# A change to a kernel

A Trainium2 kernel in Tile. Each change is traced through the code before it is run; then its result is given, and at the end why.

## The inputs

From the reference program:

~~~python
D_MODEL = 1024
BATCH = 1
SEQ = 128
DEPTH = 1
DEC_BATCH = 1
DEC_SEQ = 512
PAST_LEN = 128
GRID_W = 64
N_FOURIER_GROUPS = 4
FOURIER_GROUP_W = 128
D_FOURIER = N_FOURIER_GROUPS * FOURIER_GROUP_W
N_HEADS = 4
DK_HEAD = 128
DV_HEAD = 256
DK_TOT = N_HEADS * DK_HEAD
DV_TOT = N_HEADS * DV_HEAD
GATE_RANK = 16
GATE_TEMP = 16.0
CHUNK = 32
D_FF = 2816
N_MOD = 9
RMS_EPS = 1e-6
POS_BASE = 10000.0
IN_COLS = D_FOURIER + 2 * DK_TOT + 2 * DV_TOT + 2 * GATE_RANK + 2 * D_MODEL
kernel_name = "hybrid_fnet_gla_macaron_dit_step"
_drawn_inputs = setup_inputs
def setup_inputs(seed: int = 0) -> dict:
    key = jax.random.key(seed)
    ks = jax.random.split(key, 32)
    L, D = DEPTH, D_MODEL
    def nrm(k, shape, scale):
        return jax.random.normal(k, shape, jnp.float32) * scale
    def gain(k, shape):
        return 1.0 + 0.02 * jax.random.normal(k, shape, jnp.float32)
    st_shape = (DEC_BATCH, L, N_HEADS, DK_HEAD, DV_HEAD)
    return {
        "x_prompt": nrm(ks[0], (BATCH, SEQ, D), 1.0),
        "x_sample": nrm(ks[1], (DEC_BATCH, DEC_SEQ, D), 1.0),
        "state_gla_fwd": nrm(ks[2], st_shape, 1.0),
        "state_gla_bwd": nrm(ks[3], st_shape, 1.0),
        "c": nrm(ks[4], (DEC_BATCH, D), 1.0),
        "c_ctx": nrm(ks[5], (D,), 1.0),
        "w_ada": nrm(ks[6], (L, D, N_MOD * D), D ** -0.5),
        "b_ada": nrm(ks[7], (L, N_MOD * D), 0.02),
        "norm_ffn1": gain(ks[8], (L, D)),
        "w_ffn1_gate": nrm(ks[9], (L, D, D_FF), D ** -0.5),
        "w_ffn1_up": nrm(ks[10], (L, D, D_FF), D ** -0.5),
        "w_ffn1_down": nrm(ks[11], (L, D_FF, D), D_FF ** -0.5),
        "norm_mix": gain(ks[12], (L, D)),
        "w_in": nrm(ks[13], (L, D, IN_COLS), D ** -0.5),
        "w_alpha_fwd": nrm(ks[14], (L, GATE_RANK, DK_TOT), GATE_RANK ** -0.5),
        "b_alpha_fwd": nrm(ks[15], (L, DK_TOT), 0.1),
        "w_alpha_bwd": nrm(ks[16], (L, GATE_RANK, DK_TOT), GATE_RANK ** -0.5),
        "b_alpha_bwd": nrm(ks[17], (L, DK_TOT), 0.1),
        "gla_norm": gain(ks[18], (L, DV_TOT)),
        "w_proj_fourier": nrm(ks[19], (L, D_FOURIER, D), D_FOURIER ** -0.5),
        "w_proj_gla": nrm(ks[20], (L, DV_TOT, D), DV_TOT ** -0.5),
        "w_out": nrm(ks[21], (L, D, D), D ** -0.5),
        "norm_ffn2": gain(ks[22], (L, D)),
        "w_ffn2_gate": nrm(ks[23], (L, D, D_FF), D ** -0.5),
        "w_ffn2_up": nrm(ks[24], (L, D, D_FF), D ** -0.5),
        "w_ffn2_down": nrm(ks[25], (L, D_FF, D), D_FF ** -0.5),
        "final_norm": gain(ks[26], (D,)),
    }
def setup_inputs(seed=0):
    import zlib
    import numpy as np
    out = dict(_drawn_inputs(seed))
    spreads = {}
    factors = {'state_gla_fwd': 58.955,
     'state_gla_bwd': 49.054,
     'norm_ffn1': 6.811,
     'norm_mix': 3.625,
     'gla_norm': 34.552,
     'norm_ffn2': 20.63,
     'final_norm': 7.837,
     'b_alpha_bwd': 2.691}
    for name, (base, spread) in spreads.items():
        noise = np.random.default_rng([zlib.crc32(name.encode()), seed]).standard_normal(out[name].shape)
        drawn = base * np.exp(spread * noise) if base else spread * noise
        out[name] = __import__('jax').numpy.asarray(drawn.astype(out[name].dtype))
    for name, factor in factors.items():
        out[name] = (out[name] * factor).astype(out[name].dtype)
    return out
~~~

## The kernel

This version passes the check below. Parts that the changes do not touch are left out, as marked.

~~~python
from contextlib import ExitStack
import concourse.bass as bass
import concourse.tile as tile
from concourse import mybir
from concourse._compat import with_exitstack
F32 = mybir.dt.float32
F32R = mybir.dt.float32r
U32 = mybir.dt.uint32
AF = mybir.ActivationFunctionType
ALU = mybir.AluOpType
P = 128
D = 1024
KD = 8
NL = 512
NC = 128
N = NL + NC
NH = N // 2
TT = N // P
DFF = 2816
H = 4
DV = 256
EPS = 1e-6
C_F, C_Q, C_K, C_V, C_R, C_A, C_G = 0, 512, 1024, 1536, 2560, 3584, 3616
NPAGES = 26
@with_exitstack
def trunk_kernel(ctx: ExitStack, tc: tile.TileContext, I, O):
    nc = tc.nc
    V, S, G, T, SP = nc.vector, nc.scalar, nc.gpsimd, nc.tensor, nc.sync
    const = ctx.enter_context(tc.tile_pool(name="const", bufs=1))
    pgs = ctx.enter_context(tc.tile_pool(name="pgs", bufs=NPAGES))
    wraw = ctx.enter_context(tc.tile_pool(name="wraw", bufs=2))
    wspl = ctx.enter_context(tc.tile_pool(name="wspl", bufs=4))
    small = ctx.enter_context(tc.tile_pool(name="small", bufs=2))
    psmm = ctx.enter_context(tc.tile_pool(name="psmm", bufs=2, space=bass.MemoryType.PSUM))
    pssc = ctx.enter_context(tc.tile_pool(name="pssc", bufs=1, space=bass.MemoryType.PSUM))
    pssm = ctx.enter_context(tc.tile_pool(name="pssm", bufs=2, space=bass.MemoryType.PSUM))
    dpool = ctx.enter_context(tc.tile_pool(name="dpool", bufs=1, space=bass.MemoryType.DRAM))
    uid = [0]
    def pin(start):
        last = {}
        for i in nc.cur_bb.bb.instructions[start:]:
            prev = last.get(i.engine)
            if prev is not None:
                tc.add_manual_dep(i, prev, mybir.DependencyInfo(mybir.DependencyClass.NoSync,
                                                                mybir.DependencyReason.DATA), reason="pin")
            last[i.engine] = i.name
    def mark():
        return len(nc.cur_bb.bb.instructions)
    def page(dt=F32):
        uid[0] += 1
        return pgs.tile([P, 2, N], dt, tag="pg", name=f"pg{uid[0]}")
    def mm_ps():
        uid[0] += 1
        return psmm.tile([P, 2, 512], F32, tag="mm", name=f"mm{uid[0]}")
    def sc_ps():
        uid[0] += 1
        return pssc.tile([P, 2, 512], F32, tag="sc", name=f"sc{uid[0]}")
    def sm_ps():
        uid[0] += 1
        return pssm.tile([P, 512], F32, tag="sm", name=f"sm{uid[0]}")
    def sm_tile(shape, tag, dt=F32):
        uid[0] += 1
        return small.tile(shape, dt, tag=tag, name=f"{tag}{uid[0]}")
    def load(w, r0, nk, c0, cols):
        uid[0] += 1
        raw = wraw.tile([P, 2048], F32, tag="wraw", name=f"wraw{uid[0]}")
        v = raw[:, 0:nk * cols].rearrange("p (k c) -> p k c", k=nk)
        SP.dma_start(out=v, in_=w[r0:r0 + nk * P, c0:c0 + cols].rearrange("(k p) c -> p k c", p=P))
        return v
    def split(hi, lo, src):
        S.activation(out=hi, in_=src, func=AF.Copy)
        V.tensor_tensor(out=lo, in0=src, in1=hi.bitcast(F32), op=ALU.subtract)
    def wsplit(src):
        nk, cols = src.shape[1], src.shape[2]
        uid[0] += 1
        t = wspl.tile([P, 2, 1152], F32R, tag="wspl", name=f"wspl{uid[0]}")
        hi = t[:, 0, 0:nk * cols].rearrange("p (k c) -> p k c", k=nk)
        lo = t[:, 1, 0:nk * cols].rearrange("p (k c) -> p k c", k=nk)
        split(hi, lo, src)
        return hi, lo
    def gemm_part(ps, w, acts, k, hf, nk):
        for ti, (a, b) in enumerate(((0, 0), (0, 1), (1, 0))):
            T.matmul(out=ps[:, hf, 0:NH], lhsT=w[a][:, k, :], rhs=acts[k][:, b, hf * NH:(hf + 1) * NH],
                     start=(k == 0 and ti == 0), stop=(k == nk - 1 and ti == 2))
    def gemm_w(ps, w, acts, hfs=(0, 1)):
        nk = len(acts)
        for k in range(nk):
            for ti, (a, b) in enumerate(((0, 0), (0, 1), (1, 0))):
                for hf in hfs:
                    T.matmul(out=ps[:, hf, 0:NH], lhsT=w[a][:, k, :], rhs=acts[k][:, b, hf * NH:(hf + 1) * NH],
                             start=(k == 0 and ti == 0), stop=(k == nk - 1 and ti == 2))
    def gemm_group(pss, ws, acts, hfs, hooks):
        nk = KD
        for k in range(nk):
            for ps, w in zip(pss, ws):
                for h in hfs:
                    gemm_part(ps, w, acts, k, h, nk)
            if k in hooks:
                hooks[k]()
    def ps_flat(ps):
        return ps[:, :, 0:NH]
    def halves(ap):
        return ap.rearrange("p (h n) -> p h n", h=2)
    SEGS = ((0, 0, 0, NH), (0, 1, NH, NL - NH), (1, 1, NL, NC))
    def ps_seg(ps, seg):
        _, hf, c0, n = seg
        o = c0 - hf * NH
        return ps[:, hf, o:o + n]
    def mm3(out, lhs, rhs, start=True, stop=True):
        T.matmul(out=out, lhsT=lhs[0], rhs=rhs[0], start=start, stop=False)
        T.matmul(out=out, lhsT=lhs[0], rhs=rhs[1], start=False, stop=False)
        T.matmul(out=out, lhsT=lhs[1], rhs=rhs[0], start=False, stop=stop)
    ident = const.tile([P, P + 1], F32, name="ident")
    SP.dma_start(out=ident, in_=I["k_id"])
    ones1 = ident[:, P:P + 1]
    ident = ident[:, 0:P]
    vec = page()
    rows = (("c", 8), ("c_ctx", 8), ("b_ada", 72), ("norm_ffn1", 8), ("norm_mix", 8), ("norm_ffn2", 8),
            ("b_alpha_fwd", 4), ("b_alpha_bwd", 4))
    vr = {}
    r = 0
    for name, n in rows:
        vr[name] = r
        r += n
    SP.dma_start(out=vec[0:r, 0, 0:P], in_=I["k_vecs"])
    ps = sm_ps()
    T.transpose(out=ps[:, 0:r], in_=vec[0:r, 0, 0:P], identity=ident[0:r, 0:r])
    vecT = const.tile([P, 128], F32, name="vecT")
    V.tensor_copy(vecT[:, 0:r], ps[:, 0:r])
    cs = const.tile([P, KD, 32], F32, name="cs")
    V.memset(cs, 0.0)
    S.activation(out=cs[:, :, 0:2].rearrange("p k r -> p r k"),
                 in_=vecT[:, 0:2 * KD].rearrange("p (r k) -> p r k", r=2), func=AF.Silu)
    negh = const.tile([P, 8], F32, name="negh")
    V.memset(negh, -0.5)
    eps = const.tile([P, 1], F32, name="eps")
    V.memset(eps, EPS)
    mod = const.tile([P, 9, KD, 2], F32, name="mod")
    def ada_load(i, t0=0, nt=KD):
        cols = nt * P
        kp = D // cols
        out = []
        for k0 in range(0, KD, kp):
            raw = page().rearrange("p a n -> p (a n)")[:, 0:D].rearrange("p (k c) -> p k c", k=kp)
            SP.dma_start(out=raw, in_=I["w_ada"][k0 * P:(k0 + kp) * P, i * D + t0 * P:i * D + t0 * P + cols]
                         .rearrange("(k p) c -> p k c", p=P))
            out += [raw[:, k, :] for k in range(kp)]
        return out
    def ada(i, raws, t0=0, nt=KD):
        ada_post(ada_mm(raws, nt), i, t0, nt)
    def ada_mm(raws, nt):
        ps = sm_ps()
        for k in range(KD):
            wv = raws[k].rearrange("p (t j c) -> p j t c", j=4, c=32)
            for j in range(4):
                T.matmul(out=ps[32 * j:32 * j + 32, 0:nt * 32].rearrange("p (t c) -> p t c", c=32),
                         lhsT=cs[:, k, :], rhs=wv[:, j], start=(k == 0), stop=(k == KD - 1), tile_position=(0, 32 * j))
        return ps
    def ada_post(ps, i, t0, nt):
        tmp = sm_tile([P, KD * 32], "junk")
        V.transpose(out=tmp[:, 0:nt * 32], in_=ps[:, 0:nt * 32])
        c0 = vr["b_ada"] + i * KD + t0
        V.tensor_tensor(out=mod[:, i, t0:t0 + nt, :], in0=tmp[:, 0:nt * 32].rearrange("p (t c) -> p t c", c=32)[:, :, 0:2],
                        in1=vecT[:, c0:c0 + nt].unsqueeze(2).broadcast_to([P, nt, 2]), op=ALU.add)
    gsc = {}
    def make_gsc(stage, norm, t0=0, nt=KD):
        if stage not in gsc:
            gsc[stage] = const.tile([P, KD, 2], F32, name=f"gsc{stage}")
        c0 = vr[norm] + t0
        g = vecT[:, c0:c0 + nt].unsqueeze(2).broadcast_to([P, nt, 2])
        V.scalar_tensor_tensor(out=gsc[stage][:, t0:t0 + nt], in0=mod[:, 3 * stage + 1, t0:t0 + nt], scalar=1.0, in1=g,
                               op0=ALU.add, op1=ALU.mult)
    pos = page()
# ... lines 174 to 177 left out
    X = [xpg[k // 2][:, k % 2, :] for k in range(KD)]
# ... lines 179 to 185 left out
    def tok_turn(t):
        ps = mm_ps().rearrange("p a (k n) -> p (a k) n", n=P)
        for k in range(KD):
            T.transpose(out=ps[:, k, :], in_=xin[t][:, k * P:(k + 1) * P], identity=ident)
        return ps
    def tok_load(t, ps):
        sq = xin[t].rearrange("p (k n) -> p k n", k=KD)
        for j in range(4):
            src = ps[:, 2 * j:2 * j + 2, :]
            dst = xpg[j][:, :, t * P:(t + 1) * P]
            if t == 4:
                S.activation(out=sq[:, 2 * j:2 * j + 2, :], in_=src, func=AF.Square)
            else:
                if j < 2:
# ... lines 200 to 202 left out
                V.tensor_tensor(out=dst.rearrange("p k (r c) -> p k r c", c=64),
                                in0=src.rearrange("p k (r c) -> p k r c", c=64), in1=pe, op=ALU.add)
                S.activation(out=sq[:, 2 * j:2 * j + 2, :], in_=dst, func=AF.Square)
        if t < 4:
            G.tensor_tensor(out=sq[:, 0:4], in0=sq[:, 0:4], in1=sq[:, 4:8], op=ALU.add)
    def tok_fold(t):
        sq = xin[t].rearrange("p (k n) -> p k n", k=KD)
        if t == 4:
            V.tensor_tensor(out=sq[:, 0:4], in0=sq[:, 0:4], in1=sq[:, 4:8], op=ALU.add)
        V.tensor_tensor(out=sq[:, 0:2], in0=sq[:, 0:2], in1=sq[:, 2:4], op=ALU.add)
        V.tensor_tensor(out=sq[:, 0], in0=sq[:, 0], in1=sq[:, 1], op=ALU.add)
    def tok_stats(ts):
        n = len(ts)
        ps = sm_ps()
        for i, t in enumerate(ts):
            sq = xin[t].rearrange("p (k n) -> p k n", k=KD)
            T.matmul(out=ps[:, i:i + 1], lhsT=sq[:, 0, :], rhs=ones1, start=True, stop=True)
        ms = sm_tile([P, 8], "ms")
        S.activation(out=ms[:, 0:n], in_=ps[:, 0:n], func=AF.Identity, scale=1.0 / D, bias=eps)
        rs = sm_tile([P, 8], "rs")
        G.tensor_tensor(out=rs[:, 0:n], in0=ms[:, 0:n], in1=negh[:, 0:n], op=ALU.pow)
        return rs
    def tok_widen(rs, n):
        rb = sm_tile([P, N], "g")[:, 0:n * P].rearrange("p (t c) -> p t c", t=n)
        V.tensor_copy(rb, rs[:, 0:n].unsqueeze(2).broadcast_to([P, n, P]))
        return rb
    def tok_spread(rb, n, dst):
        ps = sm_ps()
        for i in range(n):
            T.matmul(out=ps[:, i * P:(i + 1) * P], lhsT=rb[:, i, :], rhs=ident, start=True, stop=True)
        S.activation(out=dst, in_=ps[:, 0:n * P], func=AF.Copy)
    GB = 64
    NG = NH // GB
    HSEG = (((0, 0, NH),), ((0, NH, NL), (1, NL, N)))
    class Norm:
        def __init__(self, stage):
            self.stage = stage
            self.acc = page()
            self.hs = []
            self.rs = [None, None]
        def add(self, X, k, hf):
            a, b = hf * NH, (hf + 1) * NH
            if k == 0:
                S.activation(out=self.acc[:, 0, a:b], in_=X[k][:, a:b], func=AF.Square)
            else:
                sq = sm_tile([P, NH], "sqh")
                S.activation(out=sq, in_=X[k][:, a:b], func=AF.Square)
                V.tensor_tensor(out=self.acc[:, 0, a:b], in0=self.acc[:, 0, a:b], in1=sq, op=ALU.add)
        def stats(self, hf):
            a = hf * NH
            ps = sm_ps()
            for g in range(NG):
                T.matmul(out=ps[0:GB, g:g + 1], lhsT=self.acc[:, 0, a + g * GB:a + (g + 1) * GB], rhs=ones1,
                         start=True, stop=True)
            ms = sm_tile([P, 8], "ms")
            V.tensor_scalar(out=ms[0:GB, 0:NG], in0=ps[0:GB, 0:NG], scalar1=1.0 / D, scalar2=EPS,
                            op0=ALU.mult, op1=ALU.add)
            self.rs[hf] = sm_tile([P, 8], "rs")
            G.tensor_tensor(out=self.rs[hf][0:GB, 0:NG], in0=ms[0:GB, 0:NG], in1=negh[0:GB, 0:NG], op=ALU.pow)
        def spread(self, hf):
            rb = sm_tile([P, N], "t")[0:GB, 0:NG * P].rearrange("p (g c) -> p g c", g=NG)
            V.tensor_copy(rb, self.rs[hf][0:GB, 0:NG].unsqueeze(2).broadcast_to([GB, NG, P]))
            self.R = sm_ps()
            for g in range(NG):
                T.matmul(out=self.R[:, g * GB:(g + 1) * GB], lhsT=rb[:, g, :], rhs=ident[0:GB, 0:GB], start=True, stop=True)
        def apply(self, X, hf, ks=range(KD)):
            g, sh = gsc[self.stage], mod[:, 3 * self.stage]
            for k in ks:
                if len(self.hs) <= k:
                    self.hs.append(page(F32R))
                h = self.hs[k]
                t = sm_tile([P, NH], "hn")
                for r, a, b in HSEG[hf]:
                    o = a - hf * NH
                    V.scalar_tensor_tensor(out=t[:, o:o + b - a], in0=X[k][:, a:b], scalar=g[:, k, r:r + 1],
                                           in1=self.R[:, o:o + b - a], op0=ALU.mult, op1=ALU.mult)
                    S.activation(out=h[:, 0, a:b], in_=t[:, o:o + b - a], func=AF.Identity, bias=sh[:, k, r:r + 1])
                for r, a, b in HSEG[hf]:
                    o = a - hf * NH
                    V.scalar_tensor_tensor(out=h[:, 1, a:b], in0=t[:, o:o + b - a], scalar=sh[:, k, r:r + 1],
                                           in1=h[:, 0, a:b].bitcast(F32), op0=ALU.add, op1=ALU.subtract)
    def add_gated(ps, gate, X, k, hf):
        for r, a, b in HSEG[hf]:
            o = a - hf * NH
            V.scalar_tensor_tensor(out=X[k][:, a:b], in0=ps[:, hf, o:o + b - a], scalar=gate[:, k, r:r + 1],
                                   in1=X[k][:, a:b], op0=ALU.mult, op1=ALU.add)
    def halved(wd, r0, acts, gate, X, each, mid, cut=NH):
        nk = len(acts)
        for hf, c0, c1 in ((0, 0, cut), (1, cut, N)):
            for mp in range(4):
                rd = load(wd, r0, nk, mp * 256, 256)
                for m in range(2):
                    k = 2 * mp + m
                    w = wsplit(rd[:, :, m * P:(m + 1) * P])
                    ps = mm_ps()
                    for i in range(nk):
                        for ti, (a, b) in enumerate(((0, 0), (0, 1), (1, 0))):
                            T.matmul(out=ps[:, hf, 0:c1 - c0], lhsT=w[a][:, i, :], rhs=acts[i][:, b, c0:c1],
                                     start=(i == 0 and ti == 0), stop=(i == nk - 1 and ti == 2))
                    for r, a, b in ((0, c0, min(c1, NL)), (1, NL, c1)):
                        if a < b:
                            V.scalar_tensor_tensor(out=X[k][:, a:b], in0=ps[:, hf, a - c0:b - c0], scalar=gate[:, k, r:r + 1],
                                                   in1=X[k][:, a:b], op0=ALU.mult, op1=ALU.add)
                    each(k, hf)
                    if hf == 1 and k in mid:
                        mid[k]()
    def ffn(hs, wg, wu, wd, gate, X, entry, each, mid, fill=(), first=None, cut=NH):
        fill = list(fill)
        def finish(pg, pu, hid):
            g = sm_tile([P, N], "g")
            S.activation(out=halves(g), in_=ps_flat(pg), func=AF.Silu)
            t = sm_tile([P, N], "t")
            V.tensor_tensor(out=halves(t), in0=ps_flat(pu), in1=halves(g), op=ALU.mult)
            h = page(F32R)
            split(h[:, 0, :], h[:, 1, :], t)
            hid.append(h)
        for f0, nf in ((0, 8), (8, 8), (16, 6)):
            hid = []
            for fp in range(nf // 2):
                c0 = (f0 + 2 * fp) * P
                if f0 == 0 and fp == 0 and first:
                    w = first
                else:
                    rg = load(wg, 0, KD, c0, 256)
                    ru = load(wu, 0, KD, c0, 256)
                    w = [wsplit(raw[:, :, f * P:(f + 1) * P]) for f in range(2) for raw in (rg, ru)]
                if f0 == 0 and fp == 0:
                    p = [mm_ps(), mm_ps(), sc_ps()]
                    entry(p, w)
                    finish(p[0], p[1], hid)
                    pu = mm_ps()
                    gemm_w(pu, w[3], hs)
                    finish(p[2], pu, hid)
                else:
                    for f in range(2):
                        pg = mm_ps()
                        gemm_w(pg, w[2 * f], hs)
                        pu = mm_ps()
                        gemm_w(pu, w[2 * f + 1], hs)
                        finish(pg, pu, hid)
                if fill:
                    fill.pop(0)()
            if f0 == 16:
                halved(wd, f0 * P, hid, gate, X, each, mid, cut)
                continue
            for mp in range(4):
                rd = load(wd, f0 * P, nf, mp * 256, 256)
                for m in range(2):
                    w = wsplit(rd[:, :, m * P:(m + 1) * P])
                    pd = mm_ps()
                    gemm_w(pd, w, hid)
                    for hf in range(2):
                        add_gated(pd, gate, X, 2 * mp + m, hf)
    Rsb = page()
    LAG = (3, 1)
    chunks = ((0, 2), (2, 2), (4, 4))
    raws = [[ada_load(i, *chunks[0]) for i in (1, 0)]]
    strips = [load(I[w], 0, KD, 0, 256) for w in ("w_ffn1_gate", "w_ffn1_up")]
    raws += [[ada_load(i, *ch) for i in (1, 0)] for ch in chunks[1:]]
    hs1 = []
    def chunk_mod(ci):
        ada(1, raws[ci][0], *chunks[ci])
        make_gsc(0, "norm_ffn1", *chunks[ci])
        ada(0, raws[ci][1], *chunks[ci])
    def chunk_apply(ks):
        for k in ks:
            h = page(F32R)
            t = sm_tile([P, N], "t")
            for r, a, b in ((0, 0, NL), (1, NL, N)):
                sh = mod[:, 0, k, r:r + 1]
                V.scalar_tensor_tensor(out=t[:, a:b], in0=X[k][:, a:b], scalar=gsc[0][:, k, r:r + 1], in1=Rsb[:, 0, a:b],
                                       op0=ALU.mult, op1=ALU.mult)
                S.activation(out=h[:, 0, a:b], in_=t[:, a:b], func=AF.Identity, bias=sh)
            for r, a, b in ((0, 0, NL), (1, NL, N)):
                V.scalar_tensor_tensor(out=h[:, 1, a:b], in0=t[:, a:b], scalar=mod[:, 0, k, r:r + 1],
                                       in1=h[:, 0, a:b].bitcast(F32), op0=ALU.add, op1=ALU.subtract)
            hs1.append(h)
# ... lines 380 to 382 left out
    def strip_split(i):
        f, m = ((0, 0), (1, 0), (0, 1), (1, 1))[i]
        first[i] = wsplit(strips[f][:, :, m * P:(m + 1) * P])
    m0 = mark()
    for t in range(TT):
# ... lines 388 to 413 left out
        def a(ci, i):
            ada(i, raws[ci][1 - i], *chunks[ci])
            if i == 1:
                make_gsc(0, "norm_ffn1", *chunks[ci])
            else:
                chunk_apply(range(chunks[ci][0], sum(chunks[ci])))
        def g(k):
            for ps, w in zip(p, first):
                for hf in range(2):
                    gemm_part(ps, w, hs1, k, hf, KD)
        for k in range(KD):
            for ci in range(1, len(chunks)):
                for i, lag in ((1, LAG[0]), (0, LAG[1])):
                    if max(chunks[ci][0] - lag, 0) == k:
                        a(ci, i)
            g(k)
        pin(m0)
    hg = [const.tile([P, KD, 2], F32, name=f"hg{i}") for i in range(2)]
    def half_gate(t, i):
        V.tensor_scalar(out=t, in0=mod[:, i], scalar1=0.5, scalar2=None, op0=ALU.mult)
    def ada_fill(i):
        def f():
            ada(i, ada_load(i))
            if i == 2:
                half_gate(hg[0], 2)
            if i == 4:
                make_gsc(1, "norm_mix")
            if i == 7:
                make_gsc(2, "norm_ffn2")
            if i == 8:
                half_gate(hg[1], 8)
        return f
    nm2 = Norm(1)
    def norm_hooks(nm, X, hf, k1, k2):
        def f1():
            nm.stats(hf)
        def f2():
            nm.spread(hf)
            nm.apply(X, hf)
        return {k1: f1, k2: f2}
    ffn(hs1, I["w_ffn1_gate"], I["w_ffn1_up"], I["w_ffn1_down"], hg[0], X, group1,
        lambda k, hf: nm2.add(X, k, hf), norm_hooks(nm2, X, 0, 0, 1), [ada_fill(i) for i in (2, 4, 3, 5, 7, 6, 8)], first)
    h2 = nm2.hs
    mk = const.tile([P, 8, P], F32, name="mk")
    V.tensor_copy(mk[:, 0, 0:1], mod[:, 8, 0, 0:1])
    SP.dma_start(out=mk, in_=I["k_msk"])
    eye = mk[:, 0, :]
    masks = mk
    w_in = I["w_in"]
    glp = page()
    glan = glp.rearrange("p a n -> p (a n)")[:, 0:D]
    SP.dma_start(out=glan, in_=I["gla_norm"][0, :].partition_broadcast(P))
    alp = page(F32R)
    alrT = alp[0:112, 0, :]
    wal = alp[0:112, 1, 0:512]
    walr = page()[:, 0, 0:512]
    for d, name in enumerate(("w_alpha_fwd", "w_alpha_bwd")):
        for i in range(3):
            SP.dma_start(out=walr[64 * d + 16 * i:64 * d + 16 * i + 16, :], in_=I[name])
        a, b = 64 * d, 64 * d + 48
        S.activation(out=wal[a:b, :], in_=walr[a:b, :], func=AF.Copy)
        V.tensor_tensor(out=wal[b - 16:b, :], in0=walr[b - 16:b, :], in1=wal[b - 16:b, :].bitcast(F32), op=ALU.subtract)
    def tok_weights(c0, n):
        out = []
        for k0 in (0, 4):
            hi, lo = wsplit(load(w_in, k0 * P, 4, c0, n))
            out += [(hi[:, i, :], lo[:, i, :]) for i in range(4)]
        return out
    def tok_gemm(ps_out, w, t):
        for k in range(KD):
            for ti, (a, b) in enumerate(((0, 0), (0, 1), (1, 0))):
                T.matmul(out=ps_out, lhsT=h2[k][:, a, t * P:(t + 1) * P], rhs=w[k][b],
                         start=(k == 0 and ti == 0), stop=(k == KD - 1 and ti == 2))
    def tok_page():
        return page().rearrange("p a n -> p (a n)").rearrange("p (t c) -> p t c", t=TT)
    def gate_r(dst, src, hd):
        S.activation(out=dst, in_=src, func=AF.Silu)
        g = glan[:, hd * DV:(hd + 1) * DV].unsqueeze(1).broadcast_to([P, dst.shape[1], DV])
        V.tensor_tensor(out=dst, in0=dst, in1=g, op=ALU.mult)
    def proj_tok(w, n, each, ts):
        per = 512 // n
        ts = list(ts)
        ps, bank = None, 0
        while ts:
            if ps is None:
                ps, bank = (mm_ps() if len(ts) > per else sm_ps().unsqueeze(1)), 0
            now, ts = ts[:per], ts[per:]
            for i, t in enumerate(now):
                tok_gemm(ps[:, bank, i * n:(i + 1) * n], w, t)
            each(now[0], len(now), ps[:, bank, 0:len(now) * n].rearrange("p (t c) -> p t c", c=n))
            bank += 1
            if bank == ps.shape[1]:
                ps = None
    def qk_weights(hd):
        return [wsplit(load(w_in, 0, KD, c0 + hd * P, P)) for c0 in (C_Q, C_K)]
    def qk_out(pss):
        qk = page()
        for i, ps in enumerate(pss):
            S.activation(out=halves(qk[:, i, :]), in_=ps_flat(ps), func=AF.Copy, scale=QS if i == 0 else 1.0)
        return qk
    def proj_qk(hd):
        pss = []
        for w in qk_weights(hd):
            pss.append(mm_ps())
            gemm_w(pss[-1], w, h2)
        return qk_out(pss)
    def proj_v(hd):
        vt = tok_page()
        proj_tok(tok_weights(C_V + hd * DV, DV), DV,
                 lambda t, m, ps: V.tensor_copy(vt[:, t:t + m, :], ps), range(TT))
        return vt
    def proj_r(hd):
        gt = tok_page()
        proj_tok(tok_weights(C_R + hd * DV, DV), DV, lambda t, m, ps: gate_r(gt[:, t:t + m, :], ps, hd), range(TT))
        return gt
    QS = 2.0 * float(P) ** -0.5
    HL = H - 1
    g_last = tok_page()
    alr = sm_tile([P, TT, 128], "t")
    V.memset(alr[:, :, 48:64], 0.0)
    alr_d = alr.rearrange("p t (d c) -> p t d c", d=2)
    def r_alr(t, m, ps):
        src = ps[:, :, DV:DV + 32].rearrange("p t (d c) -> p t d c", d=2)
        dst = [alr_d[:, t:t + m, :, 16 * i:16 * i + 16] for i in range(3)]
        S.activation(out=dst[0].bitcast(F32R), in_=src, func=AF.Copy)
        V.tensor_tensor(out=dst[1].bitcast(F32R), in0=src, in1=dst[0], op=ALU.subtract)
        V.tensor_copy(dst[2], dst[0])
        gate_r(g_last[:, t:t + m, :], ps[:, :, 0:DV], HL)
    wqk = qk_weights(HL)
    wr = tok_weights(C_R + HL * DV, DV + 32)
    pss = [mm_ps(), mm_ps()]
    gemm_group(pss, wqk, h2, (0,), norm_hooks(nm2, X, 1, 2, 6))
    xd = dpool.tile([P, KD, N], F32, name="xd")
    for j in range(4):
        SP.dma_start(out=xd[:, 2 * j:2 * j + 2, :], in_=xpg[j])
    for t in range(2):
        ps = sm_ps()
        tok_gemm(ps[:, 0:DV + 32], wr, t)
        r_alr(t, 1, ps[:, 0:DV + 32].unsqueeze(1))
    gemm_group(pss, wqk, h2, (1,), {})
    qk_first = qk_out(pss)
    proj_tok(wr, DV + 32, r_alr, (2, 3, 4))
    ps = mm_ps()
    for t in range(TT):
        T.transpose(out=ps[0:112, t // 4, (t % 4) * P:(t % 4 + 1) * P], in_=alr[:, t, 0:112], identity=ident)
    V.tensor_copy(alrT, ps.rearrange("p a n -> p (a n)")[0:112, 0:N])
    oTt = [None] * 8
    def head(hd, qk, before):
        q2, kk = qk[:, 0, :], qk[:, 1, :]
        tot = page()
        t1 = page()
        t2 = page()
        for dr, bn in ((0, "b_alpha_fwd"), (1, "b_alpha_bwd")):
            ps = mm_ps()
            for hf in range(2):
                T.matmul(out=ps[:, hf, 0:NH], lhsT=wal[64 * dr:64 * dr + 48, hd * P:(hd + 1) * P],
                         rhs=alrT[64 * dr:64 * dr + 48, hf * NH:(hf + 1) * NH],
                         start=True, stop=True)
            bias = vecT[:, vr[bn] + hd:vr[bn] + hd + 1]
            V.tensor_scalar(out=halves(t1[:, dr, :]), in0=ps_flat(ps), scalar1=bias, scalar2=0.0, op0=ALU.add, op1=ALU.min)
            S.activation(out=halves(t2[:, dr, :]), in_=ps_flat(ps), func=AF.Abs, bias=bias)
        if before:
            before()
        tc.keep_in_program_order(S.preload_act_table_set("natural_log_exp_and_others"))
        S.activation(out=t2, in_=t2, func=AF.Exp, scale=-1.0)
        S.activation(out=t2, in_=t2, func=AF.Ln, bias=1.0)
        V.tensor_tensor(out=t1, in0=t1, in1=t2, op=ALU.subtract)
        S.activation(out=tot, in_=t1, func=AF.Exp, scale=1.0 / 16.0)
        R = page()
        L = page()
        V.scalar_tensor_tensor(out=R[:, 0, :], in0=q2, scalar=0.5, in1=tot[:, 0, :], op0=ALU.mult, op1=ALU.mult)
        V.scalar_tensor_tensor(out=L[:, 1, :], in0=q2, scalar=0.5, in1=tot[:, 1, :], op0=ALU.mult, op1=ALU.mult)
# ... lines 586 to 588 left out
        PT = pt2[:, 0, :]
# ... lines 590 to 595 left out
        V.tensor_tensor(out=PTc, in0=scf.rearrange("p (c i) -> p c i", c=TT),
                        in1=eye.unsqueeze(1).broadcast_to([P, TT, P]), op=ALU.mult)
# ... lines 598 to 602 left out
        def side(ap, h, i):
            return ap.rearrange("p (b s i) -> p b s i", s=2, i=h)[:, :, i, :]
        for l in range(7):
            h = 1 << l
# ... lines 607 to 630 left out
        vt = proj_v(hd)
        gt = g_last if hd == HL else proj_r(hd)
        kt = page().rearrange("p a n -> p (a n)")[:, 0:8 * P].rearrange("p (s c) -> p s c", s=8)
        for dr, src, cs_ in ((0, L[:, 0, :], (0, 1, 2, 4)), (1, R[:, 1, :], (1, 2, 3, 4))):
            ps = sm_ps()
            for i, c in enumerate(cs_):
                T.transpose(out=ps[:, i * P:(i + 1) * P], in_=src[:, c * P:(c + 1) * P], identity=ident)
            S.activation(out=kt[:, dr * 4:dr * 4 + 4, :], in_=ps.rearrange("p (s c) -> p s c", s=4), func=AF.Copy)
        Sst = [None, None]
        for dr, name, order in ((0, "state_gla_fwd", (0, 1, 2)), (1, "state_gla_bwd", (3, 2, 1))):
            st = page().rearrange("p a n -> p (a n)").rearrange("p (c v) -> p c v", v=DV)
            Sst[dr] = st
            SP.dma_start(out=st[:, 0 if dr == 0 else 3, :], in_=I[name][0, 0, hd])
            for c in order:
                ps = sm_ps()
                slot = c if dr == 0 else 4 + c - 1
                T.matmul(out=ps[:, 0:DV], lhsT=kt[:, slot, :], rhs=vt[:, c, :], start=True, stop=True)
                cn = c + 1 if dr == 0 else c - 1
                V.scalar_tensor_tensor(out=st[:, cn, :], in0=st[:, c, :], scalar=cur[:, dr * TT + c:dr * TT + c + 1],
                                       in1=ps[:, 0:DV], op0=ALU.mult, op1=ALU.add)
            ps = sm_ps()
            T.matmul(out=ps[:, 0:DV], lhsT=kt[:, dr * 4 + 3, :], rhs=vt[:, 4, :], start=True, stop=True)
            S.activation(out=st[:, 4, :], in_=ps[:, 0:DV], func=AF.Copy)
            SP.dma_start(out=O[2 + dr][0, 0, hd], in_=st[:, 4, :])
        op = page().rearrange("p a n -> p (a n)").rearrange("p (t c) -> p t c", t=TT)
        ssq = sm_tile([P, 8], "ssq")
        for c in range(TT):
            ps = sm_ps()
            T.matmul(out=ps[:, 0:DV], lhsT=PTc[:, c, :], rhs=vt[:, c, :], start=True, stop=(c == 4))
            if c < 4:
                T.matmul(out=ps[:, 0:DV], lhsT=R[:, 0, c * P:(c + 1) * P], rhs=Sst[0][:, c, :], start=False, stop=False)
                T.matmul(out=ps[:, 0:DV], lhsT=L[:, 1, c * P:(c + 1) * P], rhs=Sst[1][:, c, :], start=False, stop=True)
            V.tensor_copy(op[:, c, :], ps[:, 0:DV])
            junk = sm_tile([P, DV], "junk")
            S.activation(out=junk, in_=op[:, c, :], func=AF.Square, accum_out=ssq[:, c:c + 1])
        ms = sm_tile([P, 8], "ms")
        V.tensor_scalar(out=ms[:, 0:TT], in0=ssq[:, 0:TT], scalar1=1.0 / DV, scalar2=EPS, op0=ALU.mult, op1=ALU.add)
        rs = sm_tile([P, 8], "rs")
        G.tensor_tensor(out=rs[:, 0:TT], in0=ms[:, 0:TT], in1=negh[:, 0:TT], op=ALU.pow)
# ... lines 670 to 672 left out
        def turn():
            op2 = page()
            oTt[2 * hd], oTt[2 * hd + 1] = op2[:, 0, :], op2[:, 1, :]
            for e in range(2):
                ps = sc_ps()
                psf = ps.rearrange("p a n -> p (a n)")[:, 0:N]
                for c in range(TT):
                    T.transpose(out=psf[:, c * P:(c + 1) * P], in_=op[:, c, e * P:(e + 1) * P], identity=ident)
                S.activation(out=oTt[2 * hd + e], in_=psf, func=AF.Copy)
        return turn
    qk, turn = qk_first, None
    for hd in (HL, 0, 1, 2):
        turn = head(hd, qk, turn)
        if hd != 2:
            qk = proj_qk((hd + 1) % H)
    gbd = dpool.tile([P, KD, N], F32, name="gbd")
    for mp in range(4):
        rg = load(w_in, 0, KD, C_G + D + mp * 256, 256)
        for m in range(2):
            w = wsplit(rg[:, :, m * P:(m + 1) * P])
            ps = mm_ps()
            gemm_w(ps, w, h2)
            if turn:
                turn()
# ... lines 697 to 701 left out
    for j in range(4):
# ... lines 703 to 705 left out
        t = page(F32R)
        split(t[:, 0, 0:512], t[:, 1, 0:512], rawf)
        dft.append((t[:, 0, 0:512], t[:, 1, 0:512]))
    raw = page()
    SP.dma_start(out=raw[:, 0, 0:256], in_=I["k_chn"])
    SP.dma_start(out=raw[:, 1, 0:256], in_=I["k_ctx"])
    chn = page(F32R)
    split(chn[:, 0, 0:512].rearrange("p (a n) -> p a n", a=2), chn[:, 1, 0:512].rearrange("p (a n) -> p a n", a=2),
          raw[:, :, 0:256])
    cc = [chn[:, i, 0:P] for i in range(2)]
    ss = [chn[:, i, P:2 * P] for i in range(2)]
    c1 = [chn[:, i, 2 * P:3 * P] for i in range(2)]
    s1 = [chn[:, i, 3 * P:4 * P] for i in range(2)]
    mT = []
    for g in range(4):
        raw = load(w_in, 0, KD, C_F + g * P, P)
        w = wsplit(raw)
        ps = mm_ps()
        gemm_w(ps, w, h2)
        fp = page()
        f = fp[:, 0, :]
# ... lines 727 to 730 left out
        V.tensor_tensor(out=fe[:, 1:256], in0=f[:, 1:256], in1=f[:, 511:256:-1], op=ALU.add)
        V.memset(fo[:, 0:1], 0.0)
        V.tensor_tensor(out=fo[:, 1:256], in0=f[:, 1:256], in1=f[:, 511:256:-1], op=ALU.subtract)
# ... lines 734 to 737 left out
        eol = page(F32R)
        split(ehl[:, 0, 0:512], ehl[:, 1, 0:512], eo[:, 0, 0:512])
        split(eol[:, 0, 0:256], eol[:, 1, 0:256], eo[:, 1, 0:256])
        u = sc_ps()
        uf = u.rearrange("p a n -> p (a n)")
# ... lines 743 to 752 left out
        us2 = page(F32R)
        split(us[:, 0, 0:512], us[:, 1, 0:512], uf[:, 0:512])
        split(us2[:, 0, 0:256], us2[:, 1, 0:256], uf[:, 512:768])
        y = sc_ps()
        for j in range(4):
            mm3(y[:, 0, :], [us[:, i, j * P:(j + 1) * P] for i in range(2)], dft[j], start=(j == 0), stop=(j == 3))
        mm3(y[:, 1, 0:P], [us2[:, i, 0:P] for i in range(2)], c1, stop=False)
        mm3(y[:, 1, 0:P], [us2[:, i, P:2 * P] for i in range(2)], s1, start=False)
        m = page(F32R)
        yf = y.rearrange("p a n -> p (a n)")[:, 0:N]
        split(m[:, 0, :], m[:, 1, :], yf)
        mT.append(m)
    yap = [page() for _ in range(4)]
    ya = [yap[k // 2][:, k % 2, :] for k in range(KD)]
    for mp in range(4):
        rg = load(w_in, 0, KD, C_G + mp * 256, 256)
        rp = load(I["w_proj_fourier"], 0, 4, mp * 256, 256)
        for m in range(2):
            k = 2 * mp + m
            w = wsplit(rg[:, :, m * P:(m + 1) * P])
            ps = mm_ps()
            gemm_w(ps, w, h2)
            g = sm_tile([P, N], "g")
            S.activation(out=halves(g), in_=ps_flat(ps), func=AF.Sigmoid)
            w = wsplit(rp[:, :, m * P:(m + 1) * P])
            ps = mm_ps()
            gemm_w(ps, w, mT)
            V.tensor_tensor(out=halves(ya[k]), in0=ps_flat(ps), in1=halves(g), op=ALU.mult)
    ohl = []
    for e in range(8):
        t = page(F32R)
        split(t[:, 0, :], t[:, 1, :], oTt[e])
        ohl.append(t)
    yin = []
    for mp in range(4):
        rp = load(I["w_proj_gla"], 0, KD, mp * 256, 256)
        for m in range(2):
            k = 2 * mp + m
            w = wsplit(rp[:, :, m * P:(m + 1) * P])
            ps = mm_ps()
            gemm_w(ps, w, ohl)
# ... lines 794 to 798 left out
            y = page(F32R)
            split(y[:, 0, :], y[:, 1, :], t)
            yin.append(y)
    xpg = [page() for _ in range(4)]
    X = [xpg[k // 2][:, k % 2, :] for k in range(KD)]
    for j in range(4):
        SP.dma_start(out=xpg[j], in_=xd[:, 2 * j:2 * j + 2, :])
    nm3 = Norm(2)
    halved(I["w_out"], 0, yin, mod[:, 5], X, lambda k, hf: nm3.add(X, k, hf), norm_hooks(nm3, X, 0, 0, 1))
    fng = page().rearrange("p a n -> p (a n)")[:, 0:D]
    SP.dma_start(out=fng, in_=I["final_norm"].partition_broadcast(P))
# ... lines 810 to 812 left out
    for hf, g in enumerate(groups):
        Y.append([page().rearrange("p a n -> p (a n)")[:, 0:D] for _ in g])
        fss.append(const.tile([P, len(g), KD], F32, name=f"fss{hf}"))
    def each2(k, hf):
        ps = sc_ps()
        for i, t in enumerate(groups[hf]):
            T.transpose(out=ps[:, i % 2, i // 2 * P:(i // 2 + 1) * P], in_=X[k][:, t * P:(t + 1) * P], identity=ident)
        for i, t in enumerate(groups[hf]):
            src = ps[:, i % 2, i // 2 * P:(i // 2 + 1) * P]
            junk = sm_tile([P, KD * 32], "junk")
            S.activation(out=junk[:, 0:P], in_=src, func=AF.Square, accum_out=fss[hf][:, i, k:k + 1])
        for i, t in reversed(list(enumerate(groups[hf]))):
            src = ps[:, i % 2, i // 2 * P:(i // 2 + 1) * P]
            V.tensor_tensor(out=Y[hf][i][:, k * P:(k + 1) * P], in0=src, in1=fng[:, k * P:(k + 1) * P], op=ALU.mult)
    def after3(hf):
        n = len(groups[hf])
        ms = sm_tile([P, 8], "ms")
        V.tensor_reduce(out=ms[:, 0:n], in_=fss[hf], op=ALU.add, axis=mybir.AxisListType.X)
        V.tensor_scalar(out=ms[:, 0:n], in0=ms[:, 0:n], scalar1=1.0 / D, scalar2=EPS, op0=ALU.mult, op1=ALU.add)
        rs = sm_tile([P, 8], "rs")
        G.tensor_tensor(out=rs[:, 0:n], in0=ms[:, 0:n], in1=negh[:, 0:n], op=ALU.pow)
        for i, t in enumerate(groups[hf]):
            y = Y[hf][i]
            V.tensor_scalar(out=y[:, 0:640], in0=y[:, 0:640], scalar1=rs[:, i:i + 1], scalar2=None, op0=ALU.mult)
            S.activation(out=y[:, 640:D], in_=y[:, 640:D], func=AF.Copy, scale=rs[:, i:i + 1])
            SP.dma_start(out=O[1][0, t * P:(t + 1) * P, :] if t < 4 else O[0][0, :, :], in_=y)
    def group2(p, w):
        gemm_group(p, w[0:3], nm3.hs, (0,), norm_hooks(nm3, X, 1, 2, 5))
        gemm_group(p, w[0:3], nm3.hs, (1,), {})
    ffn(nm3.hs, I["w_ffn2_gate"], I["w_ffn2_up"], I["w_ffn2_down"], hg[1], X,
        group2, each2, {2: lambda: after3(0)}, cut=cut)
    after3(1)
_INS = ["x_prompt", "x_sample", "state_gla_fwd", "state_gla_bwd", "c", "c_ctx", "w_ada", "b_ada", "norm_ffn1",
        "w_ffn1_gate", "w_ffn1_up", "w_ffn1_down", "norm_mix", "w_in", "w_alpha_fwd", "b_alpha_fwd", "w_alpha_bwd",
        "b_alpha_bwd", "gla_norm", "w_proj_fourier", "w_proj_gla", "w_out", "norm_ffn2", "w_ffn2_gate", "w_ffn2_up",
        "w_ffn2_down", "final_norm"]
_LAYERED = {"w_ada", "w_ffn1_gate", "w_ffn1_up", "w_ffn1_down", "w_in", "w_alpha_fwd", "w_alpha_bwd",
            "w_proj_fourier", "w_proj_gla", "w_out", "w_ffn2_gate", "w_ffn2_up", "w_ffn2_down"}
_VECS = ["c", "c_ctx", "b_ada", "norm_ffn1", "norm_mix", "norm_ffn2", "b_alpha_fwd", "b_alpha_bwd"]
_OUTS = [((1, 128, 1024), "float32"), ((1, 512, 1024), "float32"),
         ((1, 1, 4, 128, 256), "float32"), ((1, 1, 4, 128, 256), "float32")]
def _shape_constants():
# ... lines 855 to 881 left out
    cx = (np.concatenate([np.cos(a), -np.sin(a)], 1) / np.sqrt(128.0)).astype(np.float32)
    return {"k_id": kid, "k_msk": msk, "k_pos": np.ascontiguousarray(pos), "k_dft": dft, "k_chn": chn, "k_ctx": cx}
def kernel(**inputs):
    import numpy as _np
    import concourse.bacc as _bacc
    import concourse.tile as _tile
    from concourse import mybir as _mybir
    from concourse.bass_utils import run_bass_kernel_spmd as _run
# ... lines 890 to 897 left out
    for name, a in host.items():
        arrays[f"in_{name}_dram"] = a
        ins[name] = nc.dram_tensor(f"in_{name}_dram", a.shape, _mybir.dt.from_np(a.dtype), kind="ExternalInput").ap()
    for i, (shape, dtype) in enumerate(_OUTS):
        dt = _mybir.dt.from_np(_np.dtype(dtype))
        outs.append(nc.dram_tensor(f"out_{i}_dram", shape, dt, kind="ExternalOutput").ap())
    with _tile.TileContext(nc) as tc:
        trunk_kernel(tc, ins, outs)
    r = _run(nc, [arrays], core_ids=[0])
    return tuple(r.results[0][f"out_{i}_dram"] for i in range(len(_OUTS)))
~~~

## The check

Each version is built for the chip and then run in the instruction-level simulator with its race detector on. The run must end, and the outputs must be finite and agree with the reference within bounds. A version can fail by a data race, a semaphore race, a deadlock, NaN or inf, wrong values, a read of memory that it has not written, or a refusal by the build. The simulator fills memory that was never written with NaN and refuses most reads of bytes that still belong to an earlier tile. Tile gives a tile its slot at its first write; tiles of one tag take their slots in the order in which the code first writes them, while other ready work may be reordered; a deadlock over slots is found when the kernel is built.

## Change 1, to the kernel above

~~~diff
--- before.py
+++ after.py
@@ -21,7 +21,7 @@
 DV = 256
 EPS = 1e-6
 C_F, C_Q, C_K, C_V, C_R, C_A, C_G = 0, 512, 1024, 1536, 2560, 3584, 3616
-NPAGES = 26
+NPAGES = 25
 @with_exitstack
 def trunk_kernel(ctx: ExitStack, tc: tile.TileContext, I, O):
     nc = tc.nc
~~~

### Trace

1. The diff has one hunk: `NPAGES = 26` becomes 25.
   - It touches the pool `pgs`, tag "pg", through `bufs=NPAGES`.
   - A page is [P, 2, 640] F32, or 5120 bytes per partition. One slot goes and no shape, index, PSUM bank or semaphore line changes. Space shrinks, so a space refusal cannot come from it.

2. Does any point need 26 pages at once? The opening is examined first.
   - `vec = page()` is one page. Its last printed read is the transpose into `ps`, so its slot returns early.
   - `pos = page()` is one page, read by the position add of `tok_load`.
   - `xpg` has four pages (`xpg[k // 2][:, k % 2, :]`).
   - `xin[t]` has five 1024-column buffers for TT = 5. Their allocation lies in the left-out lines 179 to 185. Both "wraw" slots are taken by the two strips, so "pg" is the fitting pool, but this is not printed.

3. The `ada_load` pages are counted next.
   - Chunk (0,2): cols = 256, kp = 4, k0 = 0, 4, so 2 pages for each i and 4 for i in (1, 0).
   - Chunk (2,2): another 4.
   - Chunk (4,4): cols = 512, kp = 2, k0 = 0, 2, 4, 6, so 4 pages for each i and 8 together.
   - The sum is 16. All are written by `raws = ...` and `raws += ...`, before `m0 = mark()`.

4. First-write order: the raws' DMAs stand in the code before the token loop, whose `tok_load` writes `xpg`. Before `xpg`, pos 1 + xin 5 + raws 16 = 22 pages are live, with `vec` returned. The four `xpg` pages bring this to 26. With 26 slots the opening fits exactly. With 25, xpg[0], xpg[1] and xpg[2] get slots 23 to 25, and xpg[3] must wait for a release.

5. What can release a page for xpg[3]?
   - `xin[0]`: `tok_load(0)` writes squares into it through j = 3, and `tok_fold` and `tok_stats` read it later. The j = 3 square reads `dst` in xpg[3], so that release lies behind the blocked write.
   - `pos`: it is needed by the later token tiles, also behind it.
   - The raws of chunk 0: they are released by the matmuls of `ada_mm`. Those need only `cs`, the raws and an "sm" bank, so they do not need xpg data.
   The question becomes where these matmuls stand on the TensorE queue.

6. `pin(m0)` chains each engine's instructions in code order from `m0` on, so the scheduler cannot move the `ada_mm` matmuls ahead.
   - The "mm" tag has two banks-pairs (`bufs=2`). `tok_turn(0)` takes one and `tok_turn(1)` the other.
   - A third `tok_turn` needs the first tile released, which needs `tok_load` to finish reading it at j = 3, which needs xpg[3].
   - If chunk 0's `ada_mm` is coded after the third `tok_turn`, TensorE waits for "mm", VectorE waits for a page, and the page waits for TensorE: a cycle.
   - If it is coded before the third turn, the two pages of raws[0][0] come free and the wait ends.
   The deciding calls are in the left-out lines 388 to 413. `for t in range(TT):` opens directly after the mark, which points to the token loop coming first; this is not proved.

7. The later peaks are taken briefly.
   - FFN 1: X 4, hs1 8, hid 8 make 20. An `ada_fill` writes 8 more, but each page is read by its own k's matmuls and returns, so five slots rotate. This closes.
   - Norm 2 at the end of FFN 1: X 4, hid 6, acc 1, h2 8 make 19. This closes.
   - Last head: h2 8, glp, oTt 3, R, L, pt2, vt, gt, kt, two states and op make at most 21 from printed names. Most of the scan (lines 598 to 630) is left out, so a tight spot there is open.
   - Fourier, g = 3: h2 8, oTt 4, dft 4, chn 1, mT 3 make 20. With fp, eo, ehl and eol this is 24 at most from printed names.
   - GLA projection: yap 4, ohl 8, yin 8 make 20.
   - Norm 3: yin 8, xpg 4, acc 1, hs 8, fng 1 make 22.
   - FFN 2: X 4, hs 8, hid 8, fng 1 make 21; the Y pages come when `hs` is finished with.
   None of these printed totals reaches 26.

8. Could the loss show as wrong data instead? Tile holds a first write until a slot is free and orders reuse itself, so a shortage yields waiting only. A race, NaN or stale read has no path from this line.

9. Weighing: the opening uses exactly 26 pages by the count in steps 3 and 4, if `xin` lies in "pg". With 25, xpg[3] waits on chunk 0's matmuls, and the pinned TensorE order with two "mm" tiles likely puts those behind the blocked token turns. The forecast is a slot deadlock found at build. The doubt lies in the unseen place of chunk 0's matmuls and allocation of `xin`.

Verdict before the run: it deadlocks (chance of passing: 24 in 100).

### Result

The version deadlocked.

~~~text
DeadlockException: Deadlock detected!
Tile mm34_177 (needed by I-178, InstMatmult from kernel.py::189) is waiting for a slot of tag 'mm' of pool 'psmm' (bufs=2); all of that tag's slots are held by mm32_150, mm33_159.
Tile pg7_101 (needed by I-174, InstTensorTensor from kernel.py::203) is waiting for a slot of tag 'pg' of pool 'pgs' (bufs=25); all of that tag's slots are held by pg10_107, pg11_109, pg12_111, pg14_114, pg15_116, pg16_118, pg17_120, pg20_126, pg21_128, pg22_130, pg23_132, pg24_134, pg25_136, pg26_138, pg27_140, pg28_142, pg29_144, pg30_146, pg31_148, pg3_97, pg4_98, pg5_99, pg6_100, pg8_102, pg9_105.
Tile wraw100_840 (needed by I-841, InstDMACopy from kernel.py::68) is waiting for a slot of tag 'wraw' of pool 'wraw' (bufs=2); all of that tag's slots are held by wraw18_122, wraw19_124.
If the tiles on a line above must be live at the same time, raise bufs= for their tag or give some of them another tag.
  line 904, in kernel: with _tile.TileContext(nc) as tc:
~~~

## Trying a fix

Steps 4 to 6 already found the fault. Line 203 waits for pg7, the fourth `xpg` page, while tag "pg" holds all 25 slots; mm34 needs mm32 or mm33. The 16 `ada_load` pages overfill the opening. A repair can defer at least one. Chunk (4, 4) with i = 0 is used last, so its four loads move.

~~~diff
--- before.py
+++ after.py
@@ -359,5 +359,5 @@
     raws = [[ada_load(i, *chunks[0]) for i in (1, 0)]]
     strips = [load(I[w], 0, KD, 0, 256) for w in ("w_ffn1_gate", "w_ffn1_up")]
-    raws += [[ada_load(i, *ch) for i in (1, 0)] for ch in chunks[1:]]
+    raws += [[ada_load(i, *chunks[1]) for i in (1, 0)], [ada_load(1, *chunks[2])]]
     hs1 = []
     def chunk_mod(ci):
@@ -422,4 +422,5 @@
                 for hf in range(2):
                     gemm_part(ps, w, hs1, k, hf, KD)
+        raws[2].append(ada_load(0, *chunks[2]))
         for k in range(KD):
             for ci in range(1, len(chunks)):
~~~

The opening now needs 1 + 5 + 12 + 4 = 22 pages; Rsb and the first two hs1 pages bring 25 even before any release. By the deferred loads, the four pages of chunk 0 and likely all five xin pages are returning, so they find slots before a(2, 0) reads them. The entry joins raws before its only printed use. The remaining risks are a left-out use of raws[2] and a later peak, likely the scan in head, above 25; both weigh less than the closed count. Chance of passing: 80 in 100.

The patched version passed the check.

The run confirms that 25 pages carry the check, later stages included; the patched version was not run on a chip. It cures the shortage and keeps `NPAGES = 25`, giving up the early issue of four loads. That all `xin` pages return by then rests on left-out lines. "its only printed use" is false: `chunk_mod` also reads `raws[ci][1]`, though no call of `chunk_mod` is printed.

## Why change 1 failed

The rule, from the message and the check's statement of Tile: a first write needs a free slot of its tag, and a slot comes free only when the last use of its tile can be ordered. Before the change, 26 slots held the whole opening, so no `xpg` write had to wait for a release that `pin(m0)` keeps behind the third `tok_turn` on TensorE.

On a chip. The build stops while the instructions are being ordered, so no program exists and nothing reaches a chip.

The trace in hindsight. Steps 4 to 6 decided it, and they hold: the page count of the opening, then the third `tok_turn` stuck behind two "mm" tiles.

Steps 2 and 6 rested on a guess about left-out lines: that `xin` lies in "pg", and that chunk 0's matmuls come after the third turn. The message's held list makes the first likely, since five held pages fit `xin`. The tile names settle the second: every helper that makes one of these tiles raises `uid`, the last `ada_load` page is pg31, and the three turns take mm32, mm33 and mm34 in a row. Chunk 0's `ada_mm` takes a number in `sm_ps`, so it is called after the third turn. The spot in the last head that step 7 left open closes with 25 slots: the patched version passed.

To carry over. When a pool's `bufs` is cut, count the tiles of that tag live at each peak, the opening burst of writes included. Where the count exceeds the slots, check whether the instruction that would free one is ordered behind a blocked one, by a pin on its engine or by a dependency.
